# Expert phase: the two-stage chunk walk is split into four steps, with the next chunk's gather and transposes issued earlier on every engine

A Trainium2 kernel in raw Bass, reviewed for correctness before it was run.

## The reference

~~~python
import math
import jax, jax.numpy as jnp
from jax import lax
import numpy as np
D_MODEL = 1024
BATCH = 1
SEQ = 1024
DEPTH = 1
DEC_BATCH = 1
DEC_SEQ = 32
PAST_LEN = 1024
CHUNK = 64
HA = 8
DKA = 128
DVA = 128
CONV_W = 4
QK_A = HA * DKA
VA = HA * DVA
C_CONV = 2 * QK_A + VA
HB = 8
DHB = 64
WB = HB * DHB
BAND_CHUNKS = 8
BAND_PAST = BAND_CHUNKS * CHUNK
REL_MIN = -(CHUNK - 1)
REL_MAX = 128
N_REL = REL_MAX - REL_MIN + 1
O_Z = C_CONV
O_B = O_Z + VA
O_A = O_B + HA
O_QKV_B = O_A + HA
O_GATE = O_QKV_B + 3 * WB
N_IN = O_GATE + 2 * D_MODEL
N_GROUPS = 4
EXP_PER_GROUP = 4
N_EXPERTS = N_GROUPS * EXP_PER_GROUP
D_EXPERT = 256
TOP_K = 2
ALPHA = (2 * DEPTH) ** 0.25
BETA_INIT = (8 * DEPTH) ** -0.25
LN_EPS = 1e-5
RMS_EPS = 1e-6
kernel_name = 'hybrid_streaming_encoder_step'
def layer_norm(x, g, b):
    xf = x.astype(jnp.float32)
    mu = jnp.mean(xf, -1, keepdims=True)
    var = jnp.mean(jnp.square(xf - mu), -1, keepdims=True)
    return ((xf - mu) * lax.rsqrt(var + LN_EPS)).astype(x.dtype) * g + b
def l2norm(x):
    return x * lax.rsqrt(jnp.sum(x * x, -1, keepdims=True) + 1e-6)
def causal_conv(u, state, w):
    T = u.shape[1]
    full = jnp.concatenate([state.astype(u.dtype), u], axis=1)
    out = full[:, 0:T] * w[0]
    for i in range(1, CONV_W):
        out = out + full[:, i:i + T] * w[i]
    return out, full[:, T:]
def gated_delta_rule(q, k, v, g, beta, s0):
    Bn, T, H, DK = q.shape
    DV = v.shape[-1]
    L = CHUNK if T % CHUNK == 0 else T
    N = T // L
    def blk(a):
        a = a.reshape((Bn, N, L, H) + a.shape[3:])
        return jnp.moveaxis(a, (1, 3), (0, 2))
    qc, kc, vc, gc, bc = blk(q), blk(k), blk(v), blk(g), blk(beta)
    G = jnp.cumsum(gc, axis=-1)
    idx = jnp.arange(L)
    causal = idx[:, None] >= idx[None, :]
    strict = idx[:, None] > idx[None, :]
    decay_in = jnp.exp(jnp.where(causal, G[..., :, None] - G[..., None, :], -jnp.inf))
    kk = jnp.einsum('nbhid,nbhjd->nbhij', kc, kc)
    M = jnp.where(strict, bc[..., :, None] * kk * decay_in, 0.0)
    eye = jnp.eye(L, dtype=jnp.float32)
    rhs = jnp.concatenate([bc[..., None] * vc, (bc * jnp.exp(G))[..., None] * kc], axis=-1)
    sol = lax.linalg.triangular_solve(M + eye, rhs, left_side=True, lower=True)
    u_v, w_k = sol[..., :DV], sol[..., DV:]
    qk = jnp.einsum('nbhid,nbhjd->nbhij', qc, kc) * decay_in
    q_dec = qc * jnp.exp(G)[..., None]
    k_dec = kc * jnp.exp(G[..., -1:] - G)[..., None]
    g_last = jnp.exp(G[..., -1])
    def step(S, xs):
        u_v_n, w_k_n, qk_n, q_dec_n, k_dec_n, g_last_n = xs
        u = u_v_n - jnp.einsum('bhld,bhdv->bhlv', w_k_n, S)
        o = jnp.einsum('bhld,bhdv->bhlv', q_dec_n, S) + jnp.einsum('bhij,bhjv->bhiv', qk_n, u)
        S = S * g_last_n[..., None, None] + jnp.einsum('bhld,bhlv->bhdv', k_dec_n, u)
        return S, o
    s_fin, o = lax.scan(step, s0, (u_v, w_k, qk, q_dec, k_dec, g_last))
    o = jnp.moveaxis(o, (0, 2), (1, 3)).reshape(Bn, T, H, DV)
    return o, s_fin
def gdn_mixer(u, z, b_raw, a_raw, conv_state, s0, conv_w, a_log, dt_bias, norm_w):
    Bn, T, _ = u.shape
    c_out, new_conv = causal_conv(u, conv_state, conv_w)
    act = jax.nn.silu(c_out.astype(jnp.float32))
    q = l2norm(act[..., :QK_A].reshape(Bn, T, HA, DKA)) * (DKA ** -0.5)
    k = l2norm(act[..., QK_A:2 * QK_A].reshape(Bn, T, HA, DKA))
    v = act[..., 2 * QK_A:].reshape(Bn, T, HA, DVA)
    beta = jax.nn.sigmoid(b_raw.astype(jnp.float32))
    g = -jnp.exp(a_log.astype(jnp.float32)) * jax.nn.softplus(a_raw.astype(jnp.float32) + dt_bias.astype(jnp.float32))
    o, s_new = gated_delta_rule(q, k, v, g, beta, s0.astype(jnp.float32))
    o = o * lax.rsqrt(jnp.mean(o * o, -1, keepdims=True) + RMS_EPS) * norm_w.astype(jnp.float32)
    o = o * jax.nn.silu(z.astype(jnp.float32)).reshape(Bn, T, HA, DVA)
    return o.reshape(Bn, T, VA).astype(u.dtype), new_conv, s_new
def rel_bias_matrix(rel_bias, dist):
    idx = jnp.clip(dist, REL_MIN, REL_MAX) - REL_MIN
    return rel_bias[:, idx].astype(jnp.float32)
def band_attention_prompt(q, k, v, rel_bias):
    Bn, T, H, Dh = q.shape
    NC = T // CHUNK
    band = (BAND_CHUNKS + 1) * CHUNK
    qc = q.reshape(Bn, NC, CHUNK, H, Dh)
    pad = jnp.zeros((Bn, BAND_PAST, H, Dh), k.dtype)
    kp = jnp.concatenate([pad, k], 1).reshape(Bn, NC + BAND_CHUNKS, CHUNK, H, Dh)
    vp = jnp.concatenate([pad, v], 1).reshape(Bn, NC + BAND_CHUNKS, CHUNK, H, Dh)
    kb = jnp.concatenate([kp[:, s:s + NC] for s in range(BAND_CHUNKS + 1)], axis=2)
    vb = jnp.concatenate([vp[:, s:s + NC] for s in range(BAND_CHUNKS + 1)], axis=2)
    qi = jnp.arange(CHUNK)
    kj = jnp.arange(band)
    bias = rel_bias_matrix(rel_bias, BAND_PAST + qi[:, None] - kj[None, :])
    valid = (jnp.arange(NC)[:, None] * CHUNK - BAND_PAST + kj[None, :]) >= 0
    s = jnp.einsum('bnqhd,bnkhd->bnhqk', qc, kb).astype(jnp.float32) * (Dh ** -0.5) + bias[None, None]
    s = jnp.where(valid[None, :, None, None, :], s, -jnp.inf)
    p = jax.nn.softmax(s, axis=-1).astype(v.dtype)
    o = jnp.einsum('bnhqk,bnkhd->bnqhd', p, vb)
    return o.reshape(Bn, T, H * Dh)
def band_attention_sample(q, k, v, cache_k, cache_v, rel_bias):
    Bn, Tn, H, Dh = q.shape
    P = cache_k.shape[1]
    kf = jnp.concatenate([cache_k.astype(k.dtype), k], 1)
    vf = jnp.concatenate([cache_v.astype(v.dtype), v], 1)
    bias = rel_bias_matrix(rel_bias, P + jnp.arange(Tn)[:, None] - jnp.arange(P + Tn)[None, :])
    s = jnp.einsum('bqhd,bkhd->bhqk', q, kf).astype(jnp.float32) * (Dh ** -0.5) + bias[None]
    p = jax.nn.softmax(s, axis=-1).astype(v.dtype)
    o = jnp.einsum('bhqk,bkhd->bqhd', p, vf)
    return o.reshape(Bn, Tn, H * Dh)
def hier_moe(h, w_rg, b_rg, w_re, b_re, w_gate_e, w_up_e, w_down_e):
    shp = h.shape
    t = h.reshape(-1, shp[-1])
    pg = jax.nn.softmax((t @ w_rg + b_rg).astype(jnp.float32), axis=-1)
    p_grp, grp = lax.top_k(pg, 1)
    le = (t @ w_re + b_re).astype(jnp.float32).reshape(-1, N_GROUPS, EXP_PER_GROUP)
    le = jnp.einsum('ng,nge->ne', jax.nn.one_hot(grp[:, 0], N_GROUPS, dtype=jnp.float32), le)
    pe_top, e_loc = lax.top_k(jax.nn.softmax(le, axis=-1), TOP_K)
    w = p_grp * pe_top / jnp.sum(pe_top, -1, keepdims=True)
    e_glob = grp * EXP_PER_GROUP + e_loc
    gates = jnp.sum(jax.nn.one_hot(e_glob, N_EXPERTS, dtype=jnp.float32) * w[..., None], axis=1)
    hg = jnp.einsum('nd,edf->nef', t, w_gate_e)
    hu = jnp.einsum('nd,edf->nef', t, w_up_e)
    act = jax.nn.silu(hg) * hu * gates[..., None].astype(t.dtype)
    return jnp.einsum('nef,efd->nd', act, w_down_e).reshape(shp)
def trunk_layer(x, c, conv_state, gdn_state, cache_k, cache_v,
                w_mod, b_mod, w_in, conv_w, a_log, dt_bias, gdn_norm_w, rel_bias,
                w_up_a, w_up_b, w_out, ln1_g, ln1_b,
                w_rg, b_rg, w_re, b_re, w_gate_e, w_up_e, w_down_e, ln2_g, ln2_b):
    Bn, T, _ = x.shape
    mod = jax.nn.silu(c) @ w_mod + b_mod
    sh1, sc1, gt1, sh2, sc2, gt2 = [m[:, None, :] for m in jnp.split(mod, 6, axis=-1)]
    h = x * (1 + sc1) + sh1
    proj = h @ w_in
    u_a = proj[..., :C_CONV]
    z_a = proj[..., O_Z:O_B]
    b_a = proj[..., O_B:O_A]
    a_a = proj[..., O_A:O_QKV_B]
    qkv_b = proj[..., O_QKV_B:O_GATE]
    g_a = proj[..., O_GATE:O_GATE + D_MODEL]
    g_b = proj[..., O_GATE + D_MODEL:]
    y_a, new_conv, new_s = gdn_mixer(u_a, z_a, b_a, a_a, conv_state, gdn_state, conv_w, a_log, dt_bias, gdn_norm_w)
    qb, kb, vb = [t.reshape(Bn, T, HB, DHB) for t in jnp.split(qkv_b, 3, axis=-1)]
    if cache_k is None:
        y_b = band_attention_prompt(qb, kb, vb, rel_bias)
        keep = min(BAND_PAST, T)
        k_rows, v_rows = kb[:, T - keep:], vb[:, T - keep:]
    else:
        y_b = band_attention_sample(qb, kb, vb, cache_k, cache_v, rel_bias)
        k_rows, v_rows = kb, vb
    mix = jax.nn.sigmoid(g_a) * (y_a @ w_up_a) + jax.nn.sigmoid(g_b) * (y_b @ w_up_b)
    x = layer_norm(ALPHA * x + (1 + gt1) * (mix @ w_out), ln1_g, ln1_b)
    h2 = x * (1 + sc2) + sh2
    ffn = hier_moe(h2, w_rg, b_rg, w_re, b_re, w_gate_e, w_up_e, w_down_e)
    x = layer_norm(ALPHA * x + (1 + gt2) * ffn, ln2_g, ln2_b)
    return x, new_conv, new_s, k_rows, v_rows
def setup_inputs(seed: int = 0) -> dict:
    key = jax.random.key(seed)
    ks = list(jax.random.split(key, 40))
    f32 = jnp.float32
    def nrm(i, shape, scale):
        return jax.random.normal(ks[i], shape, f32) * scale
    P_B = min(BAND_PAST, PAST_LEN)
    D = D_MODEL
    dt = jnp.exp(jax.random.uniform(ks[14], (DEPTH, HA), f32) * (math.log(0.1) - math.log(0.001)) + math.log(0.001))
    return {
        'x_prompt': nrm(0, (BATCH, SEQ, D), 1.0),
        'x_sample': nrm(1, (DEC_BATCH, DEC_SEQ, D), 1.0),
        'c_prompt': nrm(2, (BATCH, D), 1.0),
        'c_sample': nrm(3, (DEC_BATCH, D), 1.0),
        'state_conv_a': nrm(4, (DEPTH, DEC_BATCH, CONV_W - 1, C_CONV), 1.0),
        'state_gdn': nrm(5, (DEPTH, DEC_BATCH, HA, DKA, DVA), DKA ** -0.5),
        'cache_k_b': nrm(6, (DEPTH, DEC_BATCH, P_B, HB, DHB), 1.0),
        'cache_v_b': nrm(7, (DEPTH, DEC_BATCH, P_B, HB, DHB), 1.0),
        'ln_in_g': 1.0 + nrm(8, (D,), 0.02),
        'ln_in_b': nrm(9, (D,), 0.02),
        'w_mod': nrm(10, (DEPTH, D, 6 * D), 0.1 * D ** -0.5),
        'b_mod': nrm(11, (DEPTH, 6 * D), 0.01),
        'w_in': nrm(12, (DEPTH, D, N_IN), D ** -0.5),
        'conv_w': nrm(13, (DEPTH, CONV_W, C_CONV), CONV_W ** -0.5),
        'a_log': jnp.log(jax.random.uniform(ks[15], (DEPTH, HA), f32, 1.0, 16.0)),
        'dt_bias': dt + jnp.log(-jnp.expm1(-dt)),
        'gdn_norm_w': 1.0 + nrm(16, (DEPTH, DVA), 0.02),
        'rel_bias': nrm(17, (DEPTH, HB, N_REL), 0.5),
        'w_up_a': nrm(18, (DEPTH, VA, D), VA ** -0.5),
        'w_up_b': nrm(19, (DEPTH, WB, D), WB ** -0.5),
        'w_out': nrm(20, (DEPTH, D, D), BETA_INIT * D ** -0.5),
        'ln1_g': 1.0 + nrm(21, (DEPTH, D), 0.02),
        'ln1_b': nrm(22, (DEPTH, D), 0.02),
        'w_rg': nrm(23, (DEPTH, D, N_GROUPS), D ** -0.5),
        'b_rg': nrm(24, (DEPTH, N_GROUPS), 0.01),
        'w_re': nrm(25, (DEPTH, D, N_EXPERTS), D ** -0.5),
        'b_re': nrm(26, (DEPTH, N_EXPERTS), 0.01),
        'w_gate_e': nrm(27, (DEPTH, N_EXPERTS, D, D_EXPERT), D ** -0.5),
        'w_up_e': nrm(28, (DEPTH, N_EXPERTS, D, D_EXPERT), D ** -0.5),
        'w_down_e': nrm(29, (DEPTH, N_EXPERTS, D_EXPERT, D), BETA_INIT * D_EXPERT ** -0.5),
        'ln2_g': 1.0 + nrm(30, (DEPTH, D), 0.02),
        'ln2_b': nrm(31, (DEPTH, D), 0.02),
    }
def reference(x_prompt, x_sample, c_prompt, c_sample, state_conv_a, state_gdn, cache_k_b, cache_v_b,
              ln_in_g, ln_in_b, w_mod, b_mod, w_in, conv_w, a_log, dt_bias, gdn_norm_w, rel_bias,
              w_up_a, w_up_b, w_out, ln1_g, ln1_b, w_rg, b_rg, w_re, b_re,
              w_gate_e, w_up_e, w_down_e, ln2_g, ln2_b):
    xp = layer_norm(x_prompt, ln_in_g, ln_in_b)
    xs = layer_norm(x_sample, ln_in_g, ln_in_b)
    conv_p, conv_s, gdn_p, gdn_s, kb_p, kb_s, vb_p, vb_s = [], [], [], [], [], [], [], []
    for l in range(DEPTH):
        lw = (w_mod[l], b_mod[l], w_in[l], conv_w[l], a_log[l], dt_bias[l], gdn_norm_w[l], rel_bias[l],
              w_up_a[l], w_up_b[l], w_out[l], ln1_g[l], ln1_b[l],
              w_rg[l], b_rg[l], w_re[l], b_re[l], w_gate_e[l], w_up_e[l], w_down_e[l], ln2_g[l], ln2_b[l])
        conv0 = jnp.zeros((xp.shape[0], CONV_W - 1, C_CONV), xp.dtype)
        s0 = jnp.zeros((xp.shape[0], HA, DKA, DVA), jnp.float32)
        xp, cp, sp, kp, vp = trunk_layer(xp, c_prompt, conv0, s0, None, None, *lw)
        xs, cs, ss, ksm, vsm = trunk_layer(xs, c_sample, state_conv_a[l], state_gdn[l], cache_k_b[l], cache_v_b[l], *lw)
        conv_p.append(cp)
        conv_s.append(cs)
        gdn_p.append(sp)
        gdn_s.append(ss)
        kb_p.append(kp)
        kb_s.append(ksm)
        vb_p.append(vp)
        vb_s.append(vsm)
    return (xp, xs, jnp.stack(conv_p), jnp.stack(conv_s), jnp.stack(gdn_p), jnp.stack(gdn_s),
            jnp.stack(kb_p), jnp.stack(kb_s), jnp.stack(vb_p), jnp.stack(vb_s))
_drawn_inputs = setup_inputs
def setup_inputs(seed=0):
    import zlib
    import numpy as np
    out = dict(_drawn_inputs(seed))
    spreads = {}
    factors = {'cache_k_b': 3.554,
     'gdn_norm_w': 21.717,
     'rel_bias': 4.023,
     'b_rg': 21.983,
     'b_re': 36.947,
     'ln2_g': 7.646,
     'ln2_b': 8.011}
    for name, (base, spread) in spreads.items():
        noise = np.random.default_rng([zlib.crc32(name.encode()), seed]).standard_normal(out[name].shape)
        drawn = base * np.exp(spread * noise) if base else spread * noise
        out[name] = __import__('jax').numpy.asarray(drawn.astype(out[name].dtype))
    for name, factor in factors.items():
        out[name] = (out[name] * factor).astype(out[name].dtype)
    return out
~~~

## The kernel before

This version passed the check below.

Parts that the change does not touch are left out, as marked.

~~~python
from contextlib import ExitStack
import numpy as np
import concourse.bass as bass
from concourse import mybir
F32 = mybir.dt.float32
F32R = mybir.dt.float32r
ALU = mybir.AluOpType
ACT = mybir.ActivationFunctionType
AX = mybir.AxisListType
P = 128
D = 1024
KD = D // P
PR = 1024
SR = 32
ROWS = PR + SR
TILES = PR // P + 1
PAD = TILES * P
NJ = 3
NW = ROWS // NJ
PIN = PR - 2 * NW
HA = 8
CH = 64
CW = 4
RAW = PR + SR + 2 * (CW - 1)
SOFF = PR + 2 * (CW - 1)
CONVW = RAW - (CW - 1)
SCONV = PR + CW - 1
HB = 8
DHB = 64
PAIRS = HB // 2
BAND = 512
KT = BAND // P + 1
NREL = 192
NE = 16
NG = 4
DE = 256
ROW_SECTIONS = (2, 4, 3, 5)
MAXCH = 32
TCH = MAXCH + 4
RING = 4
TAB_E, TAB_S, TAB_END, TAB_N = 0, TCH, 2 * TCH, 2 * TCH + NE
NTAB = TAB_N + 1
ALPHA = 2.0 ** 0.25
LN_EPS = 1e-5
RMS_EPS = 1e-6
L2_EPS = 1e-6
C_ID, C_CUM, C_ONE, C_NEG, C_M16, C_MOFF, C_CH0, C_CH1, C_BLK, C_VAL, C_SUM, C_IOTA = range(12)
NCONST = 12
Q_G, Q_CUM, Q_NBETA, Q_BETA, Q_BEG, Q_KD, Q_GL0, Q_GL1 = range(8)
NQ = 8
def rows_of(t):
    return P if t < TILES - 1 else SR
class Chain:
    def __init__(self, eng, sem, base=0):
        self.eng, self.sem, self.base, self.n = eng, sem, base, 0
    def mark(self, ins):
        ins.then_inc(self.sem, 1)
        self.n += 1
    def wait(self, n=None):
        self.eng.wait_ge(self.sem, self.base + (self.n if n is None else n))
    def link(self, ins):
        self.mark(ins)
# ... lines 63 to 65 left out
class Core:
# ... lines 67 to 73 left out
    def sem(self, name):
        s = self.nc.alloc_semaphore(name=name)
        self.used.append(s)
        return s
    def run(self, phase):
# ... lines 79 to 86 left out
        for s in used:
            self.nc.release_semaphore(s)
def sb(nc, ctx, name, shape, dtype=F32):
    return ctx.enter_context(nc.sbuf_tensor(name, shape, dtype))
# ... lines 91 to 97 left out
def ln_stats(st, x, rows, stats, mv):
    half = D // 2
    for i in range(2):
        st.mark(st.eng.bn_stats(stats[0:rows, i * 6:i * 6 + 6], x[0:rows, i * half:(i + 1) * half]))
    st.wait()
    st.link(st.eng.bn_aggr(mv[0:rows, :], stats[0:rows, :]))
def phase_entry(nc, c):
    d = c.d
    NX = NWM = 4
    HALF = 512
    NCHK = 6 * D // HALF
    LEAD = 2 * D // HALF
    BA = 2 * HA
    jobs = [("mod", n) for n in range(LEAD)]
    for t in range(TILES):
        jobs += [("turn", t)]
        if LEAD + t < NCHK:
            jobs += [("mod", LEAD + t)]
        jobs += [("ba", j) for j in range(NJ) if t == min(-(-NW * (j + 1) // P), TILES - 1) and t < TILES - 1]
    jobs += [("ba", NJ - 1)]
    taken = [j for j in jobs if j[0] != "turn"]
    with ExitStack() as ctx:
        wm = [sb(nc, ctx, f"wm{i}", [P, KD, HALF]) for i in range(NWM)]
# ... lines 121 to 140 left out
        psm = [ctx.enter_context(nc.psum_tensor(f"psm{i}", [P, 512], F32)) for i in range(2)]
        ps = [ctx.enter_context(nc.psum_tensor(f"psx{i}", [P, KD, P], F32)) for i in range(2)]
        psb = ctx.enter_context(nc.psum_tensor("psba", [P, 512], F32))
        psg = ctx.enter_context(nc.psum_tensor("psg", [P, 512], F32))
# ... lines 145 to 153 left out
        with nc.Block() as block:
# ... lines 155 to 239 left out
            def _(pe):
                pe.wait_ge(silu_done, 1)
                done = 0
                for kind, n in jobs:
                    if kind == "turn":
                        if n == 0:
                            pe.wait_ge(small, 96)
# ... lines 247 to 289 left out
            def _(dve):
# ... lines 291 to 337 left out
                dve.wait_ge(nega_done, 1)
                st.mark(dve.tensor_scalar(c.adt[:, 0, :], c.adt[:, 0, :], -1.0, None, ALU.mult))
                st.mark(dve.tensor_copy(c.adt[:, 1, :], al[:, 1, :]))
                dve.wait_ge(ba_T, 1)
# ... lines 342 to 344 left out
                st.link(dve.tensor_tensor(y[:, 1, :, :], ba[:, :, HA:2 * HA],
                                          c.adt[:, 1, :].unsqueeze(1).to_broadcast([P, TILES, HA]), ALU.add))
                st.link(dve.tensor_scalar(y[:, 3, :, :], y[:, 1, :, :], 0.0, None, ALU.max))
                dve.scalar_tensor_tensor(out=flat2(y[:, 2, :, :]), in0=flat2(y[:, 3, :, :]), scalar=2.0,
                                         in1=flat2(y[:, 1, :, :]), op0=ALU.mult, op1=ALU.subtract).then_inc(sig_in, 1)
# ... lines 350 to 357 left out
                dve.tensor_tensor(gv[:, :, :], y[:, 1, :, :], valid, ALU.mult).then_inc(g_ready, 1)
                st.mark(dve.tensor_scalar(tok[Q_NBETA], tok[Q_BETA], -1.0, None, ALU.mult))
                dve.wait_ge(cum_ready, 1)
                dve.wait_ge(g_ready, 1)
# ... lines 362 to 372 left out
def phase_deltanet(nc, c):
    d = c.d
    G3 = 3
    NGRP = TILES // G3
    W3 = G3 * P
    JOBS = 4 * NJ
    NCHUNK = 2 * (TILES - 1) + 1
    with ExitStack() as ctx:
# ... lines 381 to 399 left out
        S = [buf(f"S{i}", [P, P]) for i in range(2)]
# ... lines 401 to 404 left out
        bank = [ctx.enter_context(nc.psum_tensor(f"bk{i}", [P, 512], F32)) for i in range(8)]
# ... lines 406 to 420 left out
        STAGES = 22
        def st_base(h):
            return STAGES * NGRP * h + NGRP
        with nc.Block() as block:
# ... lines 425 to 592 left out
            def _(pe):
# ... lines 594 to 607 left out
                def head(h, last):
                    fill = products(h + 1, () if last else range(JOBS))
                    def step(n):
                        for _ in range(n):
                            next(fill, None)
                    def stage(n, mms):
                        for g in range(NGRP):
# ... lines 615 to 620 left out
                    def mul(lhsT, rhs):
                        return lambda t, out: pe.matmul(out, tl(lhsT, t), tl(rhs, t), start=True, stop=True)
                    def turn(m):
                        return lambda t, out: pe.transpose(out, tl(m, t), c.consts[:, C_ID, :])
                    step(6 * KD)
                    for b in range(2):
# ... lines 627 to 633 left out
                    pe.wait_ge(s["gb"], h + 1)
                    stage(G_ROW, lambda t, out: pe.matmul(out, tl(Q, t), c.consts[:, C_CUM, :], start=True, stop=True))
                    pe.wait_ge(s["qn"], 2 * h + 2)
                    stage(KK, mul(f[1], f[1]))
                    stage(T_ET, turn(ET))
                    step(2)
                    stage(T_A, turn(A0))
                    step(2)
                    stage(A2, mul(A0T, A0))
                    stage(A2T, mul(A0, A0T))
                    stage(T_K, turn(f[1]))
                    step(2)
                    pe.wait_ge(s["st_pool"], 2 * NGRP * h + NGRP)
# ... lines 647 to 654 left out
                    pe.wait_ge(s["actv"], 3 * h + 3)
                    stage(T_V, turn(f[2]))
                    stage(R, turn(Q))
                    stage(B2, mul(A0T, A0))
                    pe.wait_ge(s["st_pool"], 2 * NGRP * h + 2 * NGRP)
# ... lines 660 to 704 left out
                    pe.wait_ge(s["on"], h + 1)
                    stage(T_O, lambda t, out: pe.transpose(out[:, 0:rows_of(t)], obuf[0:rows_of(t), t, :],
                                                           c.consts[0:rows_of(t), C_ID, 0:rows_of(t)]))
                pe.wait_ge(s["init"], 1)
# ... lines 709 to 714 left out
            def _(dve):
                PER = 14
                def head(h):
# ... lines 718 to 723 left out
                    for b in range(3):
# ... lines 725 to 727 left out
                        cvb = cv[b % 2][:, 0:CONVW]
                        st.link(dve.tensor_scalar(cvb, raw[b][:, 0:CONVW], cwh[:, b, 0:1], None, ALU.mult))
                        for k in range(1, CW):
                            ins = dve.scalar_tensor_tensor(out=cvb, in0=raw[b][:, k:k + CONVW],
# ... lines 732 to 750 left out
                    def copy(m):
                        return lambda g: dve.tensor_copy(grp(m, g), stg[g][:, 0:W3])
                    def add(m):
                        return lambda g: dve.tensor_tensor(grp(m, g), stg[g][:, 0:W3], grp(m, g), ALU.add)
                    def tiles(g):
                        return [(t, stg[g][:, (t - G3 * g) * P:(t - G3 * g + 1) * P]) for t in range(G3 * g, G3 * g + G3)]
                    def scaled(m, q):
                        return lambda g: dve.tensor_tensor(
                            grp3(m, g), psv(stg[g]), hq[:, q, G3 * g:G3 * g + G3].unsqueeze(2).to_broadcast([P, G3, P]),
                            ALU.mult)
# ... lines 761 to 799 left out
                    take(TT, copy(A0T))
                    take(QK, lambda g: dve.tensor_tensor(grp(PT, g), stg[g][:, 0:W3], grp(Dm, g), ALU.mult))
                    dve.wait_ge(s["s_free"], 32 * (h + 1))
                    dve.memset(S[0][:, :], 0.0).then_inc(s["S"], 1)
# ... lines 804 to 843 left out
def phase_attention(nc, c):
    d = c.d
    W = KT * P
    UNITS = 2 * TILES
    JOBS = 4 * NJ
    TAB = c.d["table"].shape[1]
    FIRST = P - CH
    NKS = BAND + SR
    SCALE = float(DHB) ** -0.5
    with ExitStack() as ctx:
# ... lines 854 to 871 left out
        sc = [ctx.enter_context(nc.psum_tensor(f"sc{i}", [P, 1024], F32)) for i in range(2)]
        pst = ctx.enter_context(nc.psum_tensor("pst", [P, 1024], F32))
        pso = ctx.enter_context(nc.psum_tensor("pso", [P, 512], F32))
        psy = ctx.enter_context(nc.psum_tensor("psy", [P, 512], F32))
# ... lines 876 to 879 left out
        def keys(t):
            if t == TILES - 1:
                return 0, KT, NKS
            first = max(0, t - KT + 1)
            return first, t - first + 1, (t - first + 1) * P
        def bcol(t):
            return 0 if t == TILES - 1 else (KT - keys(t)[1]) * P
        with nc.Block() as block:
# ... lines 888 to 995 left out
            def _(pe):
                def pair(p):
# ... lines 998 to 1016 left out
                    def scores(i):
                        t, e = i // 2, i % 2
                        lo, hi = e * DHB, e * DHB + DHB
                        first, n, nk = keys(t)
                        pe.wait_ge(s["x_ready"], UNITS * p + i + 1)
                        lhsT = qT[lo:hi, t * P:(t + 1) * P]
                        if t < TILES - 1:
                            pieces = [(0, min(nk, 512), kT[lo:hi, first * P:first * P + min(nk, 512)])]
                            if nk > 512:
                                pieces.append((512, nk, kT[lo:hi, first * P + 512:first * P + nk]))
                        else:
                            pieces = [(0, BAND, kc[lo:hi, :]), (BAND, NKS, kT[lo:hi, PR:ROWS])]
                        for a, b, rhs in pieces:
                            mm = pe.matmul(sc[i % 2][:, a:b], lhsT, rhs, start=True, stop=True)
                        mm.then_inc(s["sc_ready"], 1)
                    def turn(i):
                        t = i // 2
                        n = keys(t)[1]
# ... lines 1035 to 1041 left out
                    def values(i):
                        t, e = i // 2, i % 2
                        first, n, _ = keys(t)
                        pe.wait_ge(s["pt_taken"], UNITS * p + i + 2)
                        if e == 0:
                            pe.wait_ge(s["o_taken"], TILES * p + t + 1)
                        cols = slice(e * DHB, e * DHB + DHB)
                        for k in range(n):
                            m = SR if t == TILES - 1 and k == n - 1 else P
                            if t < TILES - 1:
                                rhs = v[:, first + k, cols]
                            else:
                                rhs = vc[:, k, cols] if k < n - 1 else v[0:SR, TILES - 1, cols]
# ... lines 1055 to 1061 left out
                    for i in range(UNITS + 4):
                        if i < UNITS:
                            scores(i)
                        if 1 <= i <= UNITS:
                            turn(i - 1)
                        if 2 <= i < UNITS + 2:
                            values(i - 2)
# ... lines 1069 to 1074 left out
            def _(dve):
                PER = 6 + 5 * TILES
# ... lines 1077 to 1080 left out
                for lo, hi, src in ((0, FIRST, tab[:, 0:1].to_broadcast([HB, FIRST])), (FIRST, end, tab[:, :]),
                                    (end, TAB, tab[:, NREL - 1:NREL].to_broadcast([HB, TAB - end]))):
                    dve.tensor_scalar(tab8[:, lo:hi], src, inv, None, ALU.mult).then_inc(s["tab8"], 1)
                dve.memset(qT[:, ROWS:PAD], 0.0).then_inc(s["tab8"], 1)
                for i, (n, k) in enumerate((("pj_taken", 2), ("x_ready", 2), ("p_ready", 2), ("pt_taken", 1),
                                            ("pv_ready", 2), ("o_taken", 1), ("y_taken", 1), ("init", 1))):
                    dve.memset(num[:, 1 + i // 4, i % 4:i % 4 + 1], 0.0).then_inc(s[n], k)
                def pair(p):
# ... lines 1089 to 1095 left out
                    def softmax_in(i):
# ... lines 1097 to 1101 left out
                        st.link(dve.tensor_tensor_reduce(x[i % 2][:, 0:nk], sc[i % 2][:, 0:nk],
                                                         bias[:, e, b0:b0 + nk], 1.0, -3.0e38, ALU.add, ALU.max,
                                                         num[:, i % 4, 0:1]))
                        dve.tensor_scalar(num[:, i % 4, 1:2], num[:, i % 4, 0:1], -SCALE, None,
                                          ALU.mult).then_inc(s["x_ready"], 1)
                    def scale_out(t):
# ... lines 1108 to 1128 left out
def phase_merge(nc, c):
    d = c.d
    RINGP = 3
    NUP = (HA, PAIRS)
    with ExitStack() as ctx:
# ... lines 1134 to 1139 left out
        ps = [[ctx.enter_context(nc.psum_tensor(f"pm{i}{q}", [P, 512], F32)) for q in range(2)] for i in range(RINGP)]
# ... lines 1141 to 1144 left out
        with nc.Block() as block:
# ... lines 1146 to 1214 left out
            def _(dve):
                PER = NJ
# ... lines 1217 to 1234 left out
def phase_residual(nc, c):
    d = c.d
    NR = NG + NE
    with ExitStack() as ctx:
# ... lines 1239 to 1252 left out
        psy = [ctx.enter_context(nc.psum_tensor(f"py{i}", [P, 1024], F32)) for i in range(2)]
        pst = ctx.enter_context(nc.psum_tensor("pt_x1", [P, KD, P], F32))
        psr = ctx.enter_context(nc.psum_tensor("p_rt", [P, 512], F32))
# ... lines 1256 to 1260 left out
        with nc.Block() as block:
# ... lines 1262 to 1290 left out
            def _(pe):
                def turn(t):
                    r = rows_of(t)
                    pe.wait_ge(h2_ready, t + 1)
# ... lines 1295 to 1309 left out
                for t in range(TILES):
# ... lines 1311 to 1322 left out
                    if t >= 1:
                        turn(t - 1)
                route(TILES - 2)
                turn(TILES - 1)
                route(TILES - 1)
            @block.scalar
# ... lines 1329 to 1396 left out
def phase_dispatch(nc, c):
    d = c.d
    with ExitStack() as ctx:
# ... lines 1400 to 1403 left out
        M = [buf(f"pick{i}", [P, TILES, NE]) for i in range(2)]
# ... lines 1405 to 1417 left out
        psc = ctx.enter_context(nc.psum_tensor("psc", [P, 512], F32))
        pso = ctx.enter_context(nc.psum_tensor("ps_rows", [P, 512], F32))
# ... lines 1420 to 1422 left out
        with nc.Block() as block:
# ... lines 1424 to 1434 left out
            def _(pool):
                pool.wait_ge(small, 16)
                pool.wait_ge(zero_out, 16)
                for j in range(2):
                    pool.wait_ge(slots, j + 1)
                    for t in range(TILES):
                        r = rows_of(t)
                        pool.indirect_dma_start(d["slot_rows"], bass.IndirectOffsetOnAxis(ap=c.slots[0:r, j, t:t + 1], axis=0),
                                                rid[0:r, t:t + 1], None).then_inc(scat, 16)
            @block.tensor
            def _(pe):
# ... lines 1446 to 1459 left out
            def _(dve):
# ... lines 1461 to 1494 left out
                st.mark(dve.memset(pre[:, 0, :], 0.0))
                st.mark(dve.tensor_scalar(thr[:, 0:TILES], c.consts[:, C_IOTA, 0:TILES], float(P), None, ALU.mult))
                dve.wait_ge(cnt_ready, 1)
                n = TILES * NE
                st.link(dve.tensor_copy(flat2(tot[:, :, :]), psc[:, n:2 * n]))
                for t in range(TILES):
                    st.link(dve.tensor_tensor(pre[:, t + 1, :], pre[:, t, :], tot[:, t, :], ALU.add))
                st.mark(dve.tensor_tensor(flat2(cnt[:, :, :]), psc[:, 0:n], flat2(pre[:, 0:TILES, :]), ALU.add))
                st.link(dve.tensor_tensor(cmp[:, :, :], pre[:, TILES, :].unsqueeze(2).to_broadcast([P, NE, TILES]),
                                          thr[:, 0:TILES].unsqueeze(1).to_broadcast([P, NE, TILES]), ALU.is_gt))
                st.link(dve.tensor_reduce(nch[:, :], cmp[:, :, :], AX.X, ALU.add))
                src = nch
                for i, k in enumerate((1, 2, 4, 8)):
                    dst = end[i % 2]
                    st.mark(dve.tensor_copy(dst[:, 0:k], src[:, 0:k]))
                    st.link(dve.tensor_tensor(dst[:, k:NE], src[:, k:NE], src[:, 0:NE - k], ALU.add))
                    src = dst
                ends = src
                first = end[0] if ends is end[1] else end[1]
                st.link(dve.tensor_tensor(first[:, :], ends[:, :], nch[:, :], ALU.subtract))
                st.link(dve.tensor_scalar(first[:, :], first[:, :], float(P), None, ALU.mult))
                st.link(dve.tensor_tensor(cnt[:, :, :], cnt[:, :, :], first[:, :].unsqueeze(1).to_broadcast([P, TILES, NE]), ALU.add))
                for j in range(2):
                    st.link(dve.tensor_tensor(M[j][:, :, :], M[j][:, :, :], cnt[:, :, :], ALU.mult))
                    st.link(dve.tensor_reduce(slot[:, :], M[j][:, :, :], AX.X, ALU.add))
                    dve.tensor_copy(c.slots[:, j, :], slot[:, :]).then_inc(slots, 1)
                    dve.wait_ge(slots, j + 1)
                iota = c.consts[0:1, C_IOTA, 0:TCH]
                st.link(dve.tensor_tensor(cmp2[:, :, :], iota.unsqueeze(2).to_broadcast([1, TCH, NE]),
                                          ends[0:1, :].unsqueeze(1).to_broadcast([1, TCH, NE]), ALU.is_ge))
                ex = tf[:, TAB_E:TAB_E + TCH]
                st.link(dve.tensor_reduce(ex, cmp2[:, :, :], AX.X, ALU.add))
                st.link(dve.tensor_scalar(ex, ex, float(NE - 1), None, ALU.min))
                for i in range(1, NE // RING):
                    st.link(dve.tensor_scalar(tg[:, i, :], ex, float(RING * i), -float(RING), ALU.is_ge, ALU.mult))
                src = ex
                for i in range(1, NE // RING):
                    st.link(dve.tensor_tensor(tf[:, TAB_S:TAB_S + TCH], src, tg[:, i, :], ALU.add))
                    src = tf[:, TAB_S:TAB_S + TCH]
                st.mark(dve.tensor_copy(tf[:, TAB_END:TAB_END + NE], ends[0:1, :]))
                st.link(dve.tensor_scalar(tg[:, 0, :], iota, 2.0, None, ALU.mult))
                st.link(dve.tensor_tensor(tg[:, 0, :], ends[0:1, NE - 1:NE].to_broadcast([1, TCH]), tg[:, 0, :], ALU.is_gt))
                st.link(dve.tensor_reduce(tf[:, TAB_N:TAB_N + 1], tg[:, 0, :], AX.X, ALU.add))
                st.mark(dve.tensor_copy(c.table[:, :], tf[:, :]))
                dve.wait_ge(e_out, 2)
                st.mark(dve.tensor_reduce(z1[6][:, :], z[1][:, :, :], AX.X, ALU.add))
                st.link(dve.tensor_scalar(z1[7][:, :], z1[3][:, :], 1.0, None, ALU.add))
                st.link(dve.tensor_tensor(z1[6][:, :], z1[6][:, :], z1[7][:, :], ALU.mult))
                st.link(dve.reciprocal(c.gw[:, 0, :], z1[6][:, :]))
                st.link(dve.tensor_tensor(c.gw[:, 1, :], c.gw[:, 0, :], z1[3][:, :], ALU.mult))
                dve.wait_ge(rows_T, 1)
                st.link(dve.tensor_copy(c.rows[:, :], pso[:, 0:TCH]))
def phase_experts(nc, c):
    d = c.d
    with ExitStack() as ctx:
        def pair(name, shape):
            return [sb(nc, ctx, f"{name}{i}", shape) for i in range(2)]
        xg, xgT, ab, sg = pair("xg", [P, D]), pair("xgT", [P, KD, P]), pair("ab", [P, DE]), pair("sgx", [P, DE])
        aT, ob = pair("aTx", [P, DE // P, P]), pair("ob", [P, D])
        waits = sb(nc, ctx, "wait_cell", [P, 2])
        idx = [ctx.enter_context(nc.sbuf_tensor(f"idx{i}", [P, 1], mybir.dt.int32)) for i in range(2)]
        psT = ctx.enter_context(nc.psum_tensor("psT", [P, KD, P], F32))
        psU = [ctx.enter_context(nc.psum_tensor(f"psU{i}", [P, 512], F32)) for i in range(2)]
        psA = ctx.enter_context(nc.psum_tensor("psA", [P, 512], F32))
        psD = ctx.enter_context(nc.psum_tensor("psD", [P, 1024], F32))
        g_in, o_out = [c.sem(f"e_g{i}") for i in range(2)], [c.sem(f"e_o{i}") for i in range(2)]
        (idx_ready, xT, xTa, xTd, up, sgd, a, aTt, aTs, dn, oa, od, experts_ready, init, pdone) = (
            c.sem("e_" + n) for n in ("idx", "xT", "xTa", "xTd", "up", "sg", "a", "aT", "aTs", "dn", "oa", "od",
                                      "ready", "init", "pool"))
        def turns(eng):
            return eng.value_load(c.table[0:1, TAB_N:TAB_N + 1], min_val=1, max_val=MAXCH // 2)
        def walk(eng, front, back):
            front(0, 0, 0)
            with eng.Fori(0, turns(eng)) as n:
                front(2 * n + 1, 1, n)
                back(2 * n, 0, n)
                front(2 * n + 2, 0, n + 1)
                back(2 * n + 1, 1, n)
        with nc.Block() as block:
            @block.sync
            def _(sp):
                def arrived(e, k):
                    sp.wait_ge(c.w_in[e], k)
                    sp.nop().then_inc(experts_ready, 1)
                for e in range(RING - 1):
                    arrived(e, 32)
                with sp.Fori(1, NE // RING) as m:
                    for e in range(RING):
                        last = sp.value_load(c.table[0:1, bass.ds(RING * m + (e - RING + TAB_END), 1)], min_val=0, max_val=MAXCH)
                        sp.wait_ge(dn, last + 2)
                        i = bass.ds(RING * m + e, 1)
                        sp.dma_start(c.wgu[:, e, :, :], d["w_gu"][i].rearrange("a p k c -> p (a k) c")).then_inc(c.w_in[e], 16)
                        sp.dma_start(c.wdn[:, e, :, :], d["w_dn"][i].rearrange("a p k c -> p (a k) c")).then_inc(c.w_in[e], 16)
                        if e == 0:
                            arrived(RING - 1, 32 * m)
                        else:
                            arrived(e - 1, 32 * m + 32)
                arrived(RING - 1, 32 * (NE // RING))
            @block.gpsimd
            def _(pool):
                pool.wait_ge(init, 1)
                def gather(n, b, k):
                    if not isinstance(n, int):
                        pool.wait_ge(pdone, n)
                    pool.wait_ge(idx_ready, n + 1)
                    pool.tensor_tensor(waits[:, 0:1], waits[:, 1:2], waits[:, 1:2], ALU.add).then_inc(pdone, 1)
                    pool.indirect_dma_start(xg[b][:, :], None, d["h2"],
                                            bass.IndirectOffsetOnAxis(ap=idx[b][:, 0:1], axis=0)).then_inc(g_in[b], 16)
                walk(pool, gather, lambda n, b, k: None)
            @block.tensor
            def _(pe):
                pe.wait_ge(init, 1)
                def front(n, b, k):
                    pe.wait_ge(g_in[b], 16 * k + 16)
                    pe.wait_ge(xTa, n + 1)
                    pe.wait_ge(xTd, n + 1)
                    for i in range(KD):
                        tr = pe.transpose(psT[:, i, :], xg[b][:, i * P:(i + 1) * P], c.consts[:, C_ID, :])
                    tr.then_inc(xT, 1)
                    e = pe.value_load(c.table[0:1, bass.ds(n + TAB_E, 1)], min_val=0, max_val=NE - 1)
                    place = pe.value_load(c.table[0:1, bass.ds(n + TAB_S, 1)], min_val=0, max_val=RING - 1)
                    pe.wait_ge(experts_ready, e + 1)
                    pe.wait_ge(a, n + 1)
                    pe.wait_ge(xTa, n + 2)
                    pe.wait_ge(xTd, n + 2)
                    for i in range(KD):
                        mm = pe.matmul(psU[b][:, :], xgT[b][:, i, :], c.wgu[:, bass.ds(place, 1), i, :].rearrange("p a c -> p (a c)"),
                                       start=(i == 0), stop=(i == KD - 1))
                    mm.then_inc(up, 1)
                def back(n, b, k):
                    pe.wait_ge(a, n + 3)
                    pe.wait_ge(aTs, n + 1)
                    for i in range(DE // P):
                        tr = pe.transpose(psA[:, i * P:(i + 1) * P], ab[b][:, i * P:(i + 1) * P], c.consts[:, C_ID, :])
                    tr.then_inc(aTt, 1)
                    place = pe.value_load(c.table[0:1, bass.ds(n + TAB_S, 1)], min_val=0, max_val=RING - 1)
                    pe.wait_ge(aTs, n + 2)
                    pe.wait_ge(oa, n + 1)
                    pe.wait_ge(od, n + 1)
                    for h in range(2):
                        for i in range(DE // P):
                            mm = pe.matmul(psD[:, h * 512:(h + 1) * 512], aT[b][:, i, :],
                                           c.wdn[:, bass.ds(place, 1), i, h * 512:(h + 1) * 512].rearrange("p a c -> p (a c)"),
                                           start=(i == 0), stop=(i == DE // P - 1))
                    mm.then_inc(dn, 1)
                walk(pe, front, back)
            @block.scalar
            def _(act):
                for b in range(2):
                    act.dma_start(ob[b][:, 0:KD], d["x1"][0:P, 0:KD]).then_inc(o_out[b], 16)
                act.wait_ge(init, 1)
                def front(n, b, k):
                    act.wait_ge(xT, n + 3)
                    act.wait_ge(up, n + 1)
                    act.activation(xgT[b][:, 0:KD // 2, :], psT[:, 0:KD // 2, :], ACT.Copy).then_inc(xTa, 1)
                    act.wait_ge(up, n + 3)
                    act.wait_ge(a, n + 1)
                    act.activation(sg[b][:, :], psU[b][:, 0:DE], ACT.Silu).then_inc(sgd, 1)
                def back(n, b, k):
                    act.wait_ge(aTt, n + 3)
                    act.wait_ge(dn, n + 1)
                    act.activation(flat2(aT[b][:, :, :]), psA[:, 0:DE], ACT.Copy).then_inc(aTs, 1)
                    act.wait_ge(dn, n + 3)
                    act.wait_ge(o_out[b], 16 * k + 16)
                    act.activation(ob[b][:, 0:512], psD[:, 0:512], ACT.Copy).then_inc(oa, 1)
                    act.wait_ge(oa, n + 2)
                    act.wait_ge(od, n + 2)
                    act.dma_start(d["expert_out"].rearrange("(c p) n -> c p n", p=P)[bass.ds(n, 1)].rearrange("a p n -> (a p) n"),
                                  ob[b][:, :]).then_inc(o_out[b], 16)
                walk(act, front, back)
                last = act.value_load(c.table[0:1, TAB_N:TAB_N + 1], min_val=1, max_val=MAXCH // 2)
                for b in range(2):
                    act.wait_ge(o_out[b], 16 * last + 16)
                    act.activation(ob[b][0:1, 0:1], ob[b][0:1, 0:1], ACT.Copy)
            @block.vector
            def _(dve):
                for sem, n in ((xT, 2), (xTa, 1), (xTd, 1), (up, 2), (a, 2), (aTt, 2), (aTs, 1), (dn, 2), (oa, 1), (od, 1)):
                    dve.nop().then_inc(sem, n)
                def index(n, b):
                    dve.wait_ge(xT, n + 1)
                    dve.tensor_copy(idx[b][:, :], c.rows[:, bass.ds(n, 1)]).then_inc(idx_ready, 1)
                dve.memset(waits[:, :], 0.0).then_inc(init, 1)
                index(0, 0)
                index(1, 1)
                def front(n, b, k):
                    dve.wait_ge(xT, n + 3)
                    dve.wait_ge(up, n + 1)
                    dve.tensor_copy(xgT[b][:, KD // 2:KD, :], psT[:, KD // 2:KD, :]).then_inc(xTd, 1)
                    index(n + 2, b)
                    dve.wait_ge(sgd, n + 1)
                    dve.wait_ge(aTt, n + 1)
                    dve.tensor_tensor(ab[b][:, :], psU[b][:, DE:2 * DE], sg[b][:, :], ALU.mult).then_inc(a, 1)
                def back(n, b, k):
                    dve.wait_ge(dn, n + 3)
                    dve.wait_ge(o_out[b], 16 * k + 16)
                    dve.tensor_copy(ob[b][:, 512:1024], psD[:, 512:1024]).then_inc(od, 1)
                walk(dve, front, back)
def phase_final(nc, c):
    d = c.d
    NX = 4
    with ExitStack() as ctx:
        def buf(name, shape):
            return sb(nc, ctx, name, shape)
        gt = buf("gt2", [P, 2, D])
        lng, lnb = buf("l2g", [P, D]), buf("l2b", [P, D])
        x1 = [buf(f"xf{i}", [P, D]) for i in range(NX)]
        eo = [[buf(f"eo{i}{j}", [P, D]) for j in range(2)] for i in range(NX)]
        stats, mv = buf("stats2", [P, 12]), buf("mv2", [P, TILES, 2])
        std, rstd, eps = buf("std2", [P, TILES]), buf("rstd2", [P, TILES]), buf("eps2", [P, 2])
        x_in, y_out, e_in = ([c.sem(f"f_{n}{i}") for i in range(NX)] for n in ("xin", "yout", "ein"))
        small, e_scaled, var_ready, std_ready, norm, gained, y_ready, chain, init, e_used = (c.sem("f_" + n) for n in (
            "small", "escaled", "var", "std", "norm", "gained", "y", "chain", "init", "eused"))
        with nc.Block() as block:
            @block.sync
            def _(sp):
                def load(t):
                    sp.dma_start(x1[t % NX][0:rows_of(t), :], d["x1"][t * P:t * P + rows_of(t), :]).then_inc(x_in[t % NX], 16)
                load(0)
                rows = d["gate_rows"].rearrange("(g s k) c -> g s (k c)", g=4, s=2)
                for st in range(2):
                    sp.dma_start(gt[:, st, :], rows[3, st].partition_broadcast(P)).then_inc(small, 16)
                sp.dma_start(lng[:, :], d["ln2_g"].partition_broadcast(P)).then_inc(small, 16)
                sp.dma_start(lnb[:, :], d["ln2_b"].partition_broadcast(P)).then_inc(small, 16)
                for t in range(1, NX):
                    load(t)
                for t in range(TILES):
                    sp.wait_ge(y_ready, t + 1)
                    sp.dma_start(d["y"][t * P:t * P + rows_of(t), :], x1[t % NX][0:rows_of(t), :]).then_inc(y_out[t % NX], 16)
                    n = t - 1 + NX
                    if NX <= n < TILES:
                        sp.wait_ge(y_out[n % NX], 16 * (n // NX))
                        load(n)
                for i, q in enumerate(y_out):
                    sp.wait_ge(q, 16 * len(range(i, TILES, NX)))
            @block.gpsimd
            def _(pool):
                def gather(t):
                    r = rows_of(t)
                    if t >= NX:
                        pool.wait_ge(e_used, t - NX + 1)
                    for j in range(2):
                        pool.indirect_dma_start(eo[t % NX][j][0:r, :], None, d["expert_out"],
                                                bass.IndirectOffsetOnAxis(ap=c.slots[0:r, j, t:t + 1], axis=0)).then_inc(e_in[t % NX], 16)
                for t in range(NX):
                    gather(t)
                pool.wait_ge(small, 64)
                for t in range(TILES):
                    r, xn = rows_of(t), x1[t % NX]
                    if t + NX < TILES:
                        gather(t + NX)
                    pool.wait_ge(gained, t + 1)
                    pool.tensor_tensor(xn[0:r, :], xn[0:r, :], lnb[0:r, :], ALU.add).then_inc(y_ready, 1)
            @block.scalar
            def _(act):
                act.wait_ge(init, 2)
                for t in range(-1, TILES):
                    if t + 1 < TILES:
                        u = t + 1
                        r, e1 = rows_of(u), eo[u % NX][0]
                        act.wait_ge(e_in[u % NX], 32 * (u // NX + 1))
                        act.activation(e1[0:r, :], e1[0:r, :], ACT.Identity, bias=eps[0:r, 1:2],
                                       scale=c.gw[0:r, 0, u:u + 1]).then_inc(e_scaled, 1)
                    if t >= 0:
# ... lines 1758 to 1793 left out
def constants():
    r, col = np.arange(P)[:, None], np.arange(P)[None, :]
    same, blk = r // CH == col // CH, r // 16 == col // 16
    k = np.zeros((P, NCONST, P), np.float32)
# ... lines 1798 to 1811 left out
def layout(i):
    a = {k: np.asarray(v) for k, v in i.items()}
    w_in = a["w_in"][0]
    kpc = lambda m, *shape: m.reshape((KD, P) + shape)
    o = {}
    o["x"] = np.concatenate([a["x_prompt"][0], a["x_sample"][0]], 0)
# ... lines 1818 to 1846 left out
SCRATCH = {"gate_rows": (8 * KD, P), "x0": (ROWS, D), "ya": (HA, P, ROWS), "yb": (PAIRS, P, ROWS),
           "table": (HB, 768), "toeplitz": (HB, P, KT * P), "x1": (ROWS, D), "h2": (ROWS, D), "slot_rows": (TCH * P, 1),
           "expert_out": (TCH * P, D)}
OUTPUTS = {"gdn_p": (HA, P, P), "gdn_s": (HA, P, P), "tail": (P, HA, 3, 6), "kb_p": (PAIRS, P, BAND),
           "kb_s": (PAIRS, P, SR), "vb_p": (PAIRS, P, BAND // P, P), "vb_s": (PAIRS, SR, P), "y": (ROWS, D)}
def build(nc, d):
    with ExitStack() as ctx:
# ... lines 1854 to 1859 left out
        c.slots = ctx.enter_context(nc.sbuf_tensor("slots", [P, 2, TILES], mybir.dt.int32))
        c.rows = sb(nc, ctx, "slot_row_cols", [P, TCH])
        c.table = ctx.enter_context(nc.sbuf_tensor("table", [1, NTAB], mybir.dt.int32))
# ... lines 1863 to 1874 left out
        with ExitStack() as part:
            c.wgu = sb(nc, part, "wgu", [P, RING, KD, 2 * DE])
            c.wdn = sb(nc, part, "wdn", [P, RING, DE // P, D])
            c.w_in = [ctx.enter_context(nc.semaphore(f"w_in{i}")) for i in range(RING)]
# ... lines 1879 to 1881 left out
def kernel(**inputs):
# ... lines 1883 to 1886 left out
    d = {n: nc.dram_tensor("in_" + n, a.shape, F32, kind="ExternalInput").ap() for n, a in arrays.items()}
    for n, shape in SCRATCH.items():
        d[n] = nc.dram_tensor("tmp_" + n, shape, F32, kind=SCRATCH_KIND).ap()
    for n, shape in OUTPUTS.items():
        d[n] = nc.dram_tensor("out_" + n, shape, F32, kind="ExternalOutput").ap()
# ... lines 1892 to 1898 left out
    vs = r["out_vb_s"].transpose(1, 0, 2).reshape(1, 1, SR, HB, DHB)
    return (y[None, :PR], y[None, PR:], tail[None, None, 0], tail[None, None, 1],
            r["out_gdn_p"][None, None], r["out_gdn_s"][None, None], kp, ks, vp, vs)
SCRATCH_KIND = "Internal"
~~~

## The change

The expert loop used to run each chunk as a "front" (transpose, gate/up matmul, SiLU, product) and a "back" (transpose, down matmul, store). The change splits these into `turn`, `first`, `turn2` and `second`, and orders them so that the transposes of one chunk stand between the dependent steps of another. TensorE then has independent work while ScalarE and VectorE evacuate PSUM. Two gathers and transposes now precede the loop, and the loop runs one chunk further ahead.

~~~diff
--- before.py
+++ after.py
@@ -1562,15 +1562,23 @@
             c.sem("e_" + n) for n in ("idx", "xT", "xTa", "xTd", "up", "sg", "a", "aT", "aTs", "dn", "oa", "od",
                                       "ready", "init", "pool"))
         def turns(eng):
             return eng.value_load(c.table[0:1, TAB_N:TAB_N + 1], min_val=1, max_val=MAXCH // 2)
-        def walk(eng, front, back):
-            front(0, 0, 0)
+        def walk(eng, turn, first, turn2, second):
+            turn(0, 0, 0)
+            first(0, 0)
+            turn(1, 1, 0)
             with eng.Fori(0, turns(eng)) as n:
-                front(2 * n + 1, 1, n)
-                back(2 * n, 0, n)
-                front(2 * n + 2, 0, n + 1)
-                back(2 * n + 1, 1, n)
+                first(2 * n + 1, 1)
+                turn2(2 * n, 0)
+                turn(2 * n + 2, 0, n + 1)
+                second(2 * n, 0, n)
+                first(2 * n + 2, 0)
+                turn2(2 * n + 1, 1)
+                turn(2 * n + 3, 1, n + 1)
+                second(2 * n + 1, 1, n)
+        def nothing(*_):
+            pass
         with nc.Block() as block:
             @block.sync
             def _(sp):
                 def arrived(e, k):
@@ -1599,19 +1607,20 @@
                     pool.wait_ge(idx_ready, n + 1)
                     pool.tensor_tensor(waits[:, 0:1], waits[:, 1:2], waits[:, 1:2], ALU.add).then_inc(pdone, 1)
                     pool.indirect_dma_start(xg[b][:, :], None, d["h2"],
                                             bass.IndirectOffsetOnAxis(ap=idx[b][:, 0:1], axis=0)).then_inc(g_in[b], 16)
-                walk(pool, gather, lambda n, b, k: None)
+                walk(pool, gather, nothing, nothing, nothing)
             @block.tensor
             def _(pe):
                 pe.wait_ge(init, 1)
-                def front(n, b, k):
+                def turn(n, b, k):
                     pe.wait_ge(g_in[b], 16 * k + 16)
                     pe.wait_ge(xTa, n + 1)
                     pe.wait_ge(xTd, n + 1)
                     for i in range(KD):
                         tr = pe.transpose(psT[:, i, :], xg[b][:, i * P:(i + 1) * P], c.consts[:, C_ID, :])
                     tr.then_inc(xT, 1)
+                def first(n, b):
                     e = pe.value_load(c.table[0:1, bass.ds(n + TAB_E, 1)], min_val=0, max_val=NE - 1)
                     place = pe.value_load(c.table[0:1, bass.ds(n + TAB_S, 1)], min_val=0, max_val=RING - 1)
                     pe.wait_ge(experts_ready, e + 1)
                     pe.wait_ge(a, n + 1)
@@ -1620,14 +1629,15 @@
                     for i in range(KD):
                         mm = pe.matmul(psU[b][:, :], xgT[b][:, i, :], c.wgu[:, bass.ds(place, 1), i, :].rearrange("p a c -> p (a c)"),
                                        start=(i == 0), stop=(i == KD - 1))
                     mm.then_inc(up, 1)
-                def back(n, b, k):
+                def turn2(n, b):
                     pe.wait_ge(a, n + 3)
                     pe.wait_ge(aTs, n + 1)
                     for i in range(DE // P):
                         tr = pe.transpose(psA[:, i * P:(i + 1) * P], ab[b][:, i * P:(i + 1) * P], c.consts[:, C_ID, :])
                     tr.then_inc(aTt, 1)
+                def second(n, b, k):
                     place = pe.value_load(c.table[0:1, bass.ds(n + TAB_S, 1)], min_val=0, max_val=RING - 1)
                     pe.wait_ge(aTs, n + 2)
                     pe.wait_ge(oa, n + 1)
                     pe.wait_ge(od, n + 1)
@@ -1636,33 +1646,35 @@
                             mm = pe.matmul(psD[:, h * 512:(h + 1) * 512], aT[b][:, i, :],
                                            c.wdn[:, bass.ds(place, 1), i, h * 512:(h + 1) * 512].rearrange("p a c -> p (a c)"),
                                            start=(i == 0), stop=(i == DE // P - 1))
                     mm.then_inc(dn, 1)
-                walk(pe, front, back)
+                walk(pe, turn, first, turn2, second)
             @block.scalar
             def _(act):
                 for b in range(2):
                     act.dma_start(ob[b][:, 0:KD], d["x1"][0:P, 0:KD]).then_inc(o_out[b], 16)
                 act.wait_ge(init, 1)
-                def front(n, b, k):
+                def turn(n, b, k):
                     act.wait_ge(xT, n + 3)
                     act.wait_ge(up, n + 1)
                     act.activation(xgT[b][:, 0:KD // 2, :], psT[:, 0:KD // 2, :], ACT.Copy).then_inc(xTa, 1)
+                def first(n, b):
                     act.wait_ge(up, n + 3)
                     act.wait_ge(a, n + 1)
                     act.activation(sg[b][:, :], psU[b][:, 0:DE], ACT.Silu).then_inc(sgd, 1)
-                def back(n, b, k):
+                def turn2(n, b):
                     act.wait_ge(aTt, n + 3)
                     act.wait_ge(dn, n + 1)
                     act.activation(flat2(aT[b][:, :, :]), psA[:, 0:DE], ACT.Copy).then_inc(aTs, 1)
+                def second(n, b, k):
                     act.wait_ge(dn, n + 3)
                     act.wait_ge(o_out[b], 16 * k + 16)
                     act.activation(ob[b][:, 0:512], psD[:, 0:512], ACT.Copy).then_inc(oa, 1)
                     act.wait_ge(oa, n + 2)
                     act.wait_ge(od, n + 2)
                     act.dma_start(d["expert_out"].rearrange("(c p) n -> c p n", p=P)[bass.ds(n, 1)].rearrange("a p n -> (a p) n"),
                                   ob[b][:, :]).then_inc(o_out[b], 16)
-                walk(act, front, back)
+                walk(act, turn, first, turn2, second)
                 last = act.value_load(c.table[0:1, TAB_N:TAB_N + 1], min_val=1, max_val=MAXCH // 2)
                 for b in range(2):
                     act.wait_ge(o_out[b], 16 * last + 16)
                     act.activation(ob[b][0:1, 0:1], ob[b][0:1, 0:1], ACT.Copy)
@@ -1675,21 +1687,22 @@
                     dve.tensor_copy(idx[b][:, :], c.rows[:, bass.ds(n, 1)]).then_inc(idx_ready, 1)
                 dve.memset(waits[:, :], 0.0).then_inc(init, 1)
                 index(0, 0)
                 index(1, 1)
-                def front(n, b, k):
+                def turn(n, b, k):
                     dve.wait_ge(xT, n + 3)
                     dve.wait_ge(up, n + 1)
                     dve.tensor_copy(xgT[b][:, KD // 2:KD, :], psT[:, KD // 2:KD, :]).then_inc(xTd, 1)
                     index(n + 2, b)
+                def first(n, b):
                     dve.wait_ge(sgd, n + 1)
                     dve.wait_ge(aTt, n + 1)
                     dve.tensor_tensor(ab[b][:, :], psU[b][:, DE:2 * DE], sg[b][:, :], ALU.mult).then_inc(a, 1)
-                def back(n, b, k):
+                def second(n, b, k):
                     dve.wait_ge(dn, n + 3)
                     dve.wait_ge(o_out[b], 16 * k + 16)
                     dve.tensor_copy(ob[b][:, 512:1024], psD[:, 512:1024]).then_inc(od, 1)
-                walk(dve, front, back)
+                walk(dve, turn, first, nothing, second)
 def phase_final(nc, c):
     d = c.d
     NX = 4
     with ExitStack() as ctx:
~~~

## The check

The check is the build for the chip, then a run in the instruction-level simulator with its race detector on. The run must end, and the outputs must be finite and agree with the reference within bounds. The ways it can end:

A. it passes
B. a data race: two accesses to the same memory (SBUF, PSUM or DRAM) that nothing orders, a PSUM bank conflict among them
C. a semaphore race: a wait that different increments can meet, or an increment or clear that is not ordered with a wait and can change what the wait sees
D. deadlock or hang: instructions wait on each other for ever, whether the build finds the cycle, the simulator stops, or the run times out
E. NaN or inf turns up in an output or on the way
F. wrong values: finite, but they differ from the reference by more than the check allows
G. a read of memory that was never written or still holds another tile's data, or an access out of bounds
H. the build refuses the kernel: no space, an operand or instruction that the hardware rules do not allow, or a check of the builder such as low-precision accumulation
I. the chip stops the program with an error

## The review, before the run

Let T be the number of trips, at most 16. PE and ACT run T0 F0 T1, then per trip F(2n+1) U(2n) T(2n+2) S(2n) F(2n+2) U(2n+1) T(2n+3) S(2n+1). DVE follows the same order without U. Pool runs only the T slots.

**Deadlock.** The seeds are xT 2, xTa/xTd 1, up 2, a 2, aTt 2, aTs 1, dn 2, oa/od 1.
- T0 gives xT=3. The copies give xTa=xTd=2, F0 gives up=3, then sgd=1 and a=3.
- T1 needs xTa≥2. F1 needs a≥2 and xTa≥3. U0 needs a≥3 and aTs≥1.
- T2 needs g_in[0]≥32 and xTa≥3. S0 needs aTs≥2 and oa, od≥1. F2 needs a≥3 and xTa≥4.
- Each is met by an earlier step on every engine, and the pattern repeats by two.
- F still runs one chunk ahead of S, so the weight ring's `sp.wait_ge(dn, last + 2)` sees the old relative order.

**Buffers on PE, ACT and DVE.**
- psT: T(n) waits for xTa and xTd ≥ n+1, so the copies of n-1 are done.
- xgT[b]: the copies wait for up≥n+1, so F(n-2) is done.
- psU[b] and sg[b]: a≥n+1, so product n-2 is done. The product follows SiLU through sgd, so ACT and DVE do not meet in that bank.
- ab[b]: aTt≥n+1. psA: aTs≥n+1. aT[b]: dn≥n+1.
- psD: oa and od ≥ n+1, and ACT and DVE read different banks. ob[b]: `o_out` at 16k+16.
- psT's two halves are also one bank each. Seven banks are used.

**Gather.** idx[b] and xg[b] are reused after xT≥n+3, which follows PE's wait on `g_in`. The k arguments are right: T(2n+2) and T(2n+3) both use n+1. The last gather, 2T+1, is consumed by PE's last turn, so none is left in flight.

**Bounds.** `index(n + 2, b)` now reaches column 2T+3 ≤ 35, and `c.rows` has TCH = 36 columns, all copied from PSUM. F still stops at 2T. The extra chunk is transposed and copied but never multiplied or stored. Numerics do not change.

**Pool's wait cell: least trusted.** Every gather executes `pool.tensor_tensor(waits[:, 0:1], waits[:, 1:2], waits[:, 1:2], ALU.add).then_inc(pdone, 1)`, so every gather writes the same column. Only `pool.wait_ge(pdone, n)` orders one write after the previous one, and it stands under `if not isinstance(n, int)`.

In the old walk the only Python-integer call was `front(0, 0, 0)`, where nothing precedes. Chunk 1 came from the loop as 2n+1, a register expression, and waited for pdone≥1. The new walk calls `turn(0, 0, 0)` and `turn(1, 1, 0)` before the loop. For n = 1 the guard now skips a wait that is needed.

Nothing else supplies that order. `idx_ready` ≥ 2 comes from DVE's `index(1, 1)`, which waits only for the seeded xT=2 and on nothing from Pool. The indirect DMA between them issues without waiting for the first add. Gather 2 waits for pdone≥2, so only the pair 0→1 is open.

Both writes store zero, so no value can go wrong. A detector that asks for a semaphore between same-engine accesses would still report write after write. The Trainium skill's GPSIMD Engine Reference says consecutive Pool instructions are not a barrier between the Q7 cores. The same cores write the same partitions here, so silicon order is probably harmless.

The surrounding code suggests a strict detector. The `pdone` wait has no other purpose, the attention phase seeds its semaphores from distinct `num` cells, and `dve.wait_ge(slots, j + 1)` guards reuse of `slot` on one engine. The doubt left is whether the detector treats in-order Pool writes as ordered.

Chances: A 0.23, B 0.68, C 0.03, D 0.02, E 0.005, F 0.01, G 0.01, H 0.01, I 0.005.

Forecast: B.

## The result

The version failed with a data race.

~~~text
RaceCondition: Single-core race (core 0)
WRITE(wait_cell) without proper synchronization with prior op WRITE(wait_cell) which is Pool instruction #284, but this WRITE is only synchronized with Pool instructions through #283.
Prior Instruction I-7174 :  PL TensorTensor wait:S[e_idx]>=1 out=[dt.float32@wait_cell_set:[[2, 128], [1, 1]]] in=[dt.float32@wait_cell_set+1:[[2, 128], [1, 1]], dt.float32@wait_cell_set+1:[[2, 128], [1, 1]]] op=AluOpType.add  update:S[e_pool]++1
Current Instruction I-7179 :  PL TensorTensor wait:S[e_idx]>=2 out=[dt.float32@wait_cell_set:[[2, 128], [1, 1]]] in=[dt.float32@wait_cell_set+1:[[2, 128], [1, 1]], dt.float32@wait_cell_set+1:[[2, 128], [1, 1]]] op=AluOpType.add  update:S[e_pool]++1
~~~

## The repair

A later version passed the same check. Against the failing version:

~~~diff
--- before.py
+++ after.py
@@ -1596,19 +1596,19 @@
                         if e == 0:
                             arrived(RING - 1, 32 * m)
                         else:
                             arrived(e - 1, 32 * m + 32)
                 arrived(RING - 1, 32 * (NE // RING))
             @block.gpsimd
             def _(pool):
                 pool.wait_ge(init, 1)
                 def gather(n, b, k):
-                    if not isinstance(n, int):
+                    if not isinstance(n, int) or n > 0:
                         pool.wait_ge(pdone, n)
                     pool.wait_ge(idx_ready, n + 1)
                     pool.tensor_tensor(waits[:, 0:1], waits[:, 1:2], waits[:, 1:2], ALU.add).then_inc(pdone, 1)
                     pool.indirect_dma_start(xg[b][:, :], None, d["h2"],
                                             bass.IndirectOffsetOnAxis(ap=idx[b][:, 0:1], axis=0)).then_inc(g_in[b], 16)
                 walk(pool, gather, nothing, nothing, nothing)
             @block.tensor
             def _(pe):
                 pe.wait_ge(init, 1)
~~~

## Why

**The lines at fault.** The change moved a second gather out of the loop. The new `walk` begins with `turn(0, 0, 0)`, `first(0, 0)`, `turn(1, 1, 0)`, and on Pool `turn` is `gather`. `gather` itself was not edited. It still reads:

`if not isinstance(n, int):`
`    pool.wait_ge(pdone, n)`

In the old walk only `front(0, 0, 0)` passed a Python integer. Chunk 1 was reached inside the loop as `2 * n + 1`, built from the loop's register, so it took the guard's branch and waited for `pdone` ≥ 1. In the new walk chunk 1 arrives as the literal 1, the test is false, and the wait is not emitted.

**How the message comes about.** Every gather runs `pool.tensor_tensor(waits[:, 0:1], waits[:, 1:2], waits[:, 1:2], ALU.add).then_inc(pdone, 1)`, so every gather writes column 0 of `wait_cell`. The semaphore `e_idx` is `idx_ready`, and gather n waits for n + 1 of it.

- The prior instruction, I-7174, carries `wait:S[e_idx]>=1`, so it is gather 0.
- The current instruction, I-7179, carries `wait:S[e_idx]>=2`, so it is gather 1.
- Both stand before the loop. Both write `out=[dt.float32@wait_cell_set:[[2, 128], [1, 1]]]`.

The prior write is Pool instruction #284, and the current one is "only synchronized with Pool instructions through #283". It falls short by exactly the write it repeats.

The one wait that gather 1 has is on `idx_ready`. The second increment of that semaphore comes from `index(1, 1)` on VectorE. That step waits for `xT` ≥ 2, which the seed increment of 2 at the head of the VectorE stream already meets. Nothing on that path depends on Pool's first add. The checker does not take Pool's program order as a substitute.

From gather 2 on the chain is sound. It comes from the loop as `2 * n + 2` and waits for `pdone` ≥ 2, which needs both earlier adds. Only the pair 0→1 was open.

**The repair.** Its one changed line is `if not isinstance(n, int) or n > 0:`. Gather 1 now emits `pool.wait_ge(pdone, 1)`, and the only increment that can meet it is the one on gather 0's add. Gather 0 still skips a wait that would have been for zero. This restores the order that the old walk had, rather than hiding the write from the checker.

The hunk touches nothing else, and that version passed. The split into `turn`, `first`, `turn2` and `second`, the new order of steps, the deeper lookahead and the extra last gather were therefore not a further obstacle to this check. Calling `pool.wait_ge(pdone, n)` without any guard would state the same rule, but that form was not run.

**Not settled.** The message does not tell which operation #283 is, nor through which wait the checker credits it. No time gained or lost by the new order is shown.

## On a chip

Harm on a chip is unlikely: `dve.memset(waits[:, :], 0.0)` makes both adds write zero, so either order leaves the same bytes. The GPSIMD Engine Reference of the Trainium skill says that each Q7 core starts the next instruction after finishing its own share, and both adds cover the same partitions, so for each partition the same core handles both writes; no chip run is shown.

## The review in hindsight

The review named the fault and the letter. The step that decided it was asking which calls of `gather` pass a Python integer, before and after the change: "The new walk calls `turn(0, 0, 0)` and `turn(1, 1, 0)` before the loop. For n = 1 the guard now skips a wait that is needed." It then looked for another source of order, followed `idx_ready` to `index(1, 1)` and its seeded wait, and found none. It also counted that gather 2 closes the chain, which agrees with the pair that the message names.

Its remaining doubt was whether the detector counts in-order Pool writes as ordered. The run answers that it does not in this case. The sentence "The indirect DMA between them issues without waiting for the first add" names no line, but as far as waits go the code bears it out: no `wait_ge` stands between the add and the DMA. The argument holds without it as well, since nothing in the code makes the second add wait for that DMA.

## What to carry to other kernels

When iterations are peeled out of a loop, look at every helper that tests whether its index is a Python integer: such a test may stand for "first call", and a second peeled call breaks that meaning. Write out the waits each peeled call really emits, and compare them with what the same index waited for inside the loop. Check that a scratch cell which every call writes on Pool has its writes ordered by a wait or an explicit drain, even when the value never changes, because the race detector here did not accept Pool's program order.
